# Moving the layer-0 attention norm gain from the split input-projection weights onto the transposed activations

A Trainium2 kernel in raw Bass, reviewed for correctness before it was run.

## The reference

~~~python
import math
import jax, jax.numpy as jnp
from jax import lax
import numpy as np
D_MODEL = 1024
BATCH = 1
SEQ = 256
DEPTH = 2
CHUNK = 64
Q_BLOCK = 128
ROPE_THETA = 10000.0
EPS = 1e-6
A_HEADS = 4
A_HEAD_DIM = 64
A_V_DIM = 2 * A_HEAD_DIM
B_HEADS = 8
B_KV_HEADS = 2
B_HEAD_DIM = 64
WINDOW = 128
WINDOW_CHUNKS = WINDOW // CHUNK
A_Q = A_HEADS * 2 * A_HEAD_DIM
A_K = A_HEADS * 2 * A_HEAD_DIM
A_V = A_HEADS * A_V_DIM
B_Q = B_HEADS * B_HEAD_DIM
B_K = B_KV_HEADS * B_HEAD_DIM
B_V = B_KV_HEADS * B_HEAD_DIM
L0_IN = A_Q + A_K + A_V + B_Q + B_K + B_V
L0_OUT = A_V + B_Q
L0_SPLIT = (A_Q, A_Q + A_K, A_Q + A_K + A_V, A_Q + A_K + A_V + B_Q,
            A_Q + A_K + A_V + B_Q + B_K)
C_HEADS = 16
C_Q_RANK = 256
C_KV_RANK = 128
C_NOPE = 64
C_ROPE = 32
C_V = 64
C_QK = C_NOPE + C_ROPE
C_IN = C_Q_RANK + C_KV_RANK + C_ROPE
C_OUT = C_HEADS * C_V
D_FF = 2816
N_EXPERTS = 8
TOP_K = 2
D_FF_EXPERT = 3584
kernel_name = "hybrid_diff_swa_mla_moe_trunk"
def rms_norm(x, g):
    xf = x.astype(jnp.float32)
    y = xf * lax.rsqrt(jnp.mean(xf * xf, axis=-1, keepdims=True) + EPS)
    return (y * g.astype(jnp.float32)).astype(x.dtype)
def rope_tables(seq, dim):
    pos = jnp.arange(seq, dtype=jnp.float32)
    inv = ROPE_THETA ** (-jnp.arange(0, dim, 2, dtype=jnp.float32) / dim)
    ang = pos[:, None] * inv[None, :]
    return jnp.cos(ang), jnp.sin(ang)
def apply_rope(x, cos, sin):
    shape = (1, cos.shape[0]) + (1,) * (x.ndim - 3) + (cos.shape[1],)
    c = cos.reshape(shape).astype(x.dtype)
    s = sin.reshape(shape).astype(x.dtype)
    x1, x2 = jnp.split(x, 2, axis=-1)
    return jnp.concatenate([x1 * c - x2 * s, x2 * c + x1 * s], axis=-1)
def to_blocks(x):
    nb = x.shape[1] // Q_BLOCK
    x = x.reshape((x.shape[0], nb, Q_BLOCK) + x.shape[2:])
    return jnp.moveaxis(x, 1, 0)
def from_blocks(y):
    y = jnp.moveaxis(y, 0, 1)
    return y.reshape((y.shape[0], y.shape[1] * y.shape[2]) + y.shape[3:])
def chunk_causal_mask(block_idx, seq):
    q_chunk = (block_idx * Q_BLOCK + jnp.arange(Q_BLOCK)) // CHUNK
    k_chunk = jnp.arange(seq) // CHUNK
    return k_chunk[None, :] <= q_chunk[:, None]
def masked_softmax(s, mask):
    return jax.nn.softmax(jnp.where(mask, s, -jnp.inf), axis=-1)
def diff_attention(q, k, v, lam):
    scale = A_HEAD_DIM ** -0.5
    seq = k.shape[1]
    nb = seq // Q_BLOCK
    def one_block(args):
        b, qb = args
        s = jnp.einsum('bqhmd,bkhmd->bhmqk', qb, k).astype(jnp.float32) * scale
        p = masked_softmax(s, chunk_causal_mask(b, seq))
        w = p[:, :, 0] - lam * p[:, :, 1]
        return jnp.einsum('bhqk,bkhd->bqhd', w.astype(v.dtype), v)
    return from_blocks(lax.map(one_block, (jnp.arange(nb), to_blocks(q))))
def swa_sink_attention(q, k, v, sinks):
    B, S, _, D = q.shape
    nb = S // Q_BLOCK
    G = B_HEADS // B_KV_HEADS
    scale = B_HEAD_DIM ** -0.5
    qb = q.reshape(B, nb, Q_BLOCK, B_KV_HEADS, G, D)
    def band(t):
        tp = jnp.pad(t, ((0, 0), (Q_BLOCK, 0), (0, 0), (0, 0)))
        tb = tp.reshape(B, nb + 1, Q_BLOCK, B_KV_HEADS, D)
        return jnp.concatenate([tb[:, :-1], tb[:, 1:]], axis=2)
    kb, vb = band(k), band(v)
    q_pos = jnp.arange(S).reshape(nb, Q_BLOCK)
    k_pos = jnp.arange(nb)[:, None] * Q_BLOCK - Q_BLOCK + jnp.arange(2 * Q_BLOCK)[None, :]
    qc = (q_pos // CHUNK)[:, :, None]
    kc = (k_pos // CHUNK)[:, None, :]
    mask = (k_pos >= 0)[:, None, :] & (kc <= qc) & (kc >= qc - WINDOW_CHUNKS)
    s = jnp.einsum('bnqhgd,bnkhd->bnhgqk', qb, kb).astype(jnp.float32) * scale
    s = jnp.where(mask[None, :, None, None], s, -jnp.inf)
    sink = sinks.astype(jnp.float32).reshape(1, 1, B_KV_HEADS, G, 1, 1)
    m = jnp.maximum(jnp.max(s, axis=-1, keepdims=True), sink)
    e = jnp.exp(s - m)
    p = e / (jnp.sum(e, axis=-1, keepdims=True) + jnp.exp(sink - m))
    out = jnp.einsum('bnhgqk,bnkhd->bnqhgd', p.astype(v.dtype), vb)
    return out.reshape(B, S, B_HEADS, D)
def dense_chunk_causal_attention(q, k, v, scale):
    seq = k.shape[1]
    nb = seq // Q_BLOCK
    def one_block(args):
        b, qb = args
        s = jnp.einsum('bqhd,bkhd->bhqk', qb, k).astype(jnp.float32) * scale
        p = masked_softmax(s, chunk_causal_mask(b, seq))
        return jnp.einsum('bhqk,bkhd->bqhd', p.astype(v.dtype), v)
    return from_blocks(lax.map(one_block, (jnp.arange(nb), to_blocks(q))))
def hybrid_a_b_mixer(h, w_in, a_q_norm, a_k_norm, a_lambda, a_subln,
                     b_q_norm, b_k_norm, b_sinks, w_out, cos, sin, layer):
    B, S, _ = h.shape
    z = h @ w_in
    aq, ak, av, bq, bk, bv = jnp.split(z, L0_SPLIT, axis=-1)
    aq = apply_rope(rms_norm(aq.reshape(B, S, A_HEADS, 2, A_HEAD_DIM), a_q_norm), cos, sin)
    ak = apply_rope(rms_norm(ak.reshape(B, S, A_HEADS, 2, A_HEAD_DIM), a_k_norm), cos, sin)
    av = av.reshape(B, S, A_HEADS, A_V_DIM)
    lam_init = 0.8 - 0.6 * math.exp(-0.3 * layer)
    lf = a_lambda.astype(jnp.float32)
    lam = jnp.exp(jnp.sum(lf[0] * lf[1])) - jnp.exp(jnp.sum(lf[2] * lf[3])) + lam_init
    a_out = diff_attention(aq, ak, av, lam)
    a_out = rms_norm(a_out, a_subln) * (1.0 - lam_init)
    bq = apply_rope(rms_norm(bq.reshape(B, S, B_HEADS, B_HEAD_DIM), b_q_norm), cos, sin)
    bk = apply_rope(rms_norm(bk.reshape(B, S, B_KV_HEADS, B_HEAD_DIM), b_k_norm), cos, sin)
    bv = bv.reshape(B, S, B_KV_HEADS, B_HEAD_DIM)
    b_out = swa_sink_attention(bq, bk, bv, b_sinks)
    merged = jnp.concatenate([a_out.reshape(B, S, A_V), b_out.reshape(B, S, B_Q)], axis=-1)
    return merged @ w_out
def mla_mixer(h, w_in, q_lora_norm, kv_lora_norm, w_uq, w_ukv, q_norm, k_norm,
              w_out, cos, sin):
    B, S, _ = h.shape
    z = h @ w_in
    c_q, c_kv, k_rope = jnp.split(z, (C_Q_RANK, C_Q_RANK + C_KV_RANK), axis=-1)
    c_q = rms_norm(c_q, q_lora_norm)
    c_kv = rms_norm(c_kv, kv_lora_norm)
    q = (c_q @ w_uq).reshape(B, S, C_HEADS, C_QK)
    kv = (c_kv @ w_ukv).reshape(B, S, C_HEADS, C_NOPE + C_V)
    k_nope, v = jnp.split(kv, (C_NOPE,), axis=-1)
    k_r = jnp.broadcast_to(k_rope[:, :, None, :], (B, S, C_HEADS, C_ROPE))
    k = jnp.concatenate([k_nope, k_r], axis=-1)
    q = rms_norm(q, q_norm)
    k = rms_norm(k, k_norm)
    q = jnp.concatenate([q[..., :C_NOPE], apply_rope(q[..., C_NOPE:], cos, sin)], axis=-1)
    k = jnp.concatenate([k[..., :C_NOPE], apply_rope(k[..., C_NOPE:], cos, sin)], axis=-1)
    out = dense_chunk_causal_attention(q, k, v, C_QK ** -0.5)
    return out.reshape(B, S, C_OUT) @ w_out
def swiglu(h, w_gu, w_down):
    g, u = jnp.split(h @ w_gu, 2, axis=-1)
    return (jax.nn.silu(g) * u) @ w_down
def moe_swiglu(h, w_router, w_gu, w_down):
    logits = (h @ w_router).astype(jnp.float32)
    vals, idx = lax.top_k(logits, TOP_K)
    gates = jax.nn.softmax(vals, axis=-1)
    combine = jnp.sum(jax.nn.one_hot(idx, N_EXPERTS, dtype=jnp.float32) * gates[..., None], axis=-2)
    y = jnp.zeros_like(h)
    for e in range(N_EXPERTS):
        y = y + combine[..., e:e + 1].astype(h.dtype) * swiglu(h, w_gu[e], w_down[e])
    return y
def setup_inputs(seed: int = 0) -> dict:
    key = jax.random.key(seed)
    ks = jax.random.split(key, 32)
    def w(k, shape, fan_in):
        return jax.random.normal(k, shape, jnp.float32) * fan_in ** -0.5
    def gain(k, n):
        return 1.0 + 0.05 * jax.random.normal(k, (n,), jnp.float32)
    return {
        "x": jax.random.normal(ks[0], (BATCH, SEQ, D_MODEL), jnp.float32),
        "l0_norm_attn": gain(ks[1], D_MODEL),
        "l0_w_in": w(ks[2], (D_MODEL, L0_IN), D_MODEL),
        "l0_a_q_norm": gain(ks[3], A_HEAD_DIM),
        "l0_a_k_norm": gain(ks[4], A_HEAD_DIM),
        "l0_a_lambda": 0.1 * jax.random.normal(ks[5], (4, A_HEAD_DIM), jnp.float32),
        "l0_a_subln": gain(ks[6], A_V_DIM),
        "l0_b_q_norm": gain(ks[7], B_HEAD_DIM),
        "l0_b_k_norm": gain(ks[8], B_HEAD_DIM),
        "l0_b_sinks": 0.5 * jax.random.normal(ks[9], (B_HEADS,), jnp.float32),
        "l0_w_out": w(ks[10], (L0_OUT, D_MODEL), L0_OUT),
        "l0_norm_ffn": gain(ks[11], D_MODEL),
        "l0_ffn_w_gu": w(ks[12], (D_MODEL, 2 * D_FF), D_MODEL),
        "l0_ffn_w_down": w(ks[13], (D_FF, D_MODEL), D_FF),
        "l1_norm_attn": gain(ks[14], D_MODEL),
        "l1_c_w_in": w(ks[15], (D_MODEL, C_IN), D_MODEL),
        "l1_c_q_lora_norm": gain(ks[16], C_Q_RANK),
        "l1_c_kv_lora_norm": gain(ks[17], C_KV_RANK),
        "l1_c_w_uq": w(ks[18], (C_Q_RANK, C_HEADS * C_QK), C_Q_RANK),
        "l1_c_w_ukv": w(ks[19], (C_KV_RANK, C_HEADS * (C_NOPE + C_V)), C_KV_RANK),
        "l1_c_q_norm": gain(ks[20], C_QK),
        "l1_c_k_norm": gain(ks[21], C_QK),
        "l1_c_w_out": w(ks[22], (C_OUT, D_MODEL), C_OUT),
        "l1_norm_ffn": gain(ks[23], D_MODEL),
        "l1_router": w(ks[24], (D_MODEL, N_EXPERTS), D_MODEL),
        "l1_exp_w_gu": w(ks[25], (N_EXPERTS, D_MODEL, 2 * D_FF_EXPERT), D_MODEL),
        "l1_exp_w_down": w(ks[26], (N_EXPERTS, D_FF_EXPERT, D_MODEL), D_FF_EXPERT),
    }
def reference(x, l0_norm_attn, l0_w_in, l0_a_q_norm, l0_a_k_norm, l0_a_lambda, l0_a_subln,
              l0_b_q_norm, l0_b_k_norm, l0_b_sinks, l0_w_out, l0_norm_ffn, l0_ffn_w_gu,
              l0_ffn_w_down, l1_norm_attn, l1_c_w_in, l1_c_q_lora_norm, l1_c_kv_lora_norm,
              l1_c_w_uq, l1_c_w_ukv, l1_c_q_norm, l1_c_k_norm, l1_c_w_out, l1_norm_ffn,
              l1_router, l1_exp_w_gu, l1_exp_w_down):
    seq = x.shape[1]
    cos64, sin64 = rope_tables(seq, A_HEAD_DIM)
    cos32, sin32 = rope_tables(seq, C_ROPE)
    for layer in range(DEPTH):
        if layer % 2 == 0:
            h = rms_norm(x, l0_norm_attn)
            x = x + hybrid_a_b_mixer(h, l0_w_in, l0_a_q_norm, l0_a_k_norm, l0_a_lambda,
                                     l0_a_subln, l0_b_q_norm, l0_b_k_norm, l0_b_sinks,
                                     l0_w_out, cos64, sin64, layer)
            h = rms_norm(x, l0_norm_ffn)
            x = x + swiglu(h, l0_ffn_w_gu, l0_ffn_w_down)
        else:
            h = rms_norm(x, l1_norm_attn)
            x = x + mla_mixer(h, l1_c_w_in, l1_c_q_lora_norm, l1_c_kv_lora_norm, l1_c_w_uq,
                              l1_c_w_ukv, l1_c_q_norm, l1_c_k_norm, l1_c_w_out, cos32, sin32)
            h = rms_norm(x, l1_norm_ffn)
            x = x + moe_swiglu(h, l1_router, l1_exp_w_gu, l1_exp_w_down)
    return x
_drawn_inputs = setup_inputs
def setup_inputs(seed=0):
    import zlib
    import numpy as np
    out = dict(_drawn_inputs(seed))
    spreads = {}
    factors = {'l0_b_q_norm': 4.691,
     'l0_b_k_norm': 4.711,
     'l0_b_sinks': 8.0,
     'l1_c_q_lora_norm': 3.955,
     'l1_c_kv_lora_norm': 3.08,
     'l1_c_q_norm': 8.0,
     'l1_c_k_norm': 4.146}
    for name, (base, spread) in spreads.items():
        noise = np.random.default_rng([zlib.crc32(name.encode()), seed]).standard_normal(out[name].shape)
        drawn = base * np.exp(spread * noise) if base else spread * noise
        out[name] = __import__('jax').numpy.asarray(drawn.astype(out[name].dtype))
    for name, factor in factors.items():
        out[name] = (out[name] * factor).astype(out[name].dtype)
    return out
~~~

## The kernel before

This version passed the check below.

Parts that the change does not touch are left out, as marked.

~~~python
import math
import numpy as np
import concourse.bass as bass
from concourse import mybir
from contextlib import ExitStack
P = 128
D = 1024
SEQ = 256
NT = SEQ // P
KC = D // P
CHUNK = 64
EPS = 1e-6
A_HEADS, A_MAPS, HD, A_VD = 4, 2, 64, 128
B_HEADS, B_KV = 8, 2
ZA_Q, ZA_K, ZA_V = 0, 512, 1024
ZB_Q, ZB_K, ZB_V = 1536, 2048, 2176
L0_IN = 2304
N_QK_A, N_QK_B = 16, 10
C_HEADS, C_NOPE, C_ROPE, C_V = 16, 64, 32, 64
C_QK = C_NOPE + C_ROPE
C_QR, C_KVR = 256, 128
C_IN = C_QR + C_KVR + C_ROPE
FF = 2816
NE, FFE = 8, 3584
LAM_INIT = 0.8 - 0.6 * math.exp(-0.3 * 0)
NEG = -1.0e30
COLS = 512
RING = 6
SLOTS = 3
PIECE = 2048
# ... lines 31 to 39 left out
LATE = SLOTS
IN0_HEADS = (8, 2, 8, 8)
IN0 = dense_pieces("w_in0", D, L0_IN, IN0_ORDER)
IN0 = [("w_in0", IN0_ORDER[0], c0, c1, COLS) for c0, c1 in ((0, 1), (1, 2), (2, 4), (4, 6), (6, 8))] + IN0[2:]
OUT0 = dense_pieces("w_out0", D, D)
IN1 = dense_pieces("w_in1", D, C_IN)
UQ = dense_pieces("w_uq", C_QR, C_HEADS * C_QK)
UKV = [("w_ukv", 0, 0, 1, 2048)]
OUT1 = dense_pieces("w_out1", D, D)
def ffn_pieces():
# ... lines 50 to 52 left out
    for k, w in chunks:
        step = PIECE // w
        for kind in ("ffn_g", "ffn_u"):
            out += [(kind, k, c, c + step, w) for c in range(0, KC, step)]
        if k:
            out += down(k - 1, COLS)
    return out + down(*chunks[-1])
FFN = ffn_pieces()
FFN_CHUNKS = -(-FF // COLS)
def transposes_act(k, c1):
    return k + 1 < FFN_CHUNKS and c1 == (2 if k + 2 == FFN_CHUNKS else 4)
GROUP = 32
SETS = 3
CHUNKS_DN = 4
# ... lines 67 to 74 left out
EXP = expert_order()
NU = len(EXP)
HOMES = 15
LOOP_HOMES = 14
NG = 3
CAP = NG * GROUP
GROUPS_AT = (3, 2, 3, 3, 2, 3, 3, 2)
RANK_AT = (4, 0, 1, 5, 2, 3, 6)
PASSES = 3
# ... lines 84 to 86 left out
TRANSFERS = [1] * NU
SLOT0 = [GROUP * sum(GROUPS_AT[:i]) for i in range(NE + 1)]
RUNS = ((0, 1), (1, 2), (2, 4), (4, 5), (5, 7), (7, 8))
BLOCK0 = (0, 128, 256, 384, 512, 608, SLOT0[NE])
SCATTER_AT = {2: 0, 3: 1, 5: 2, 6: 3, 7: 4}
MARKS = NT * len(RUNS)
GATHER_AT = {0: (1, 3), 2: (3, 5), 4: (5, 7), 6: (7, 8)}
GATHERS = {0: (0, 1)} | {i0: (i0, i1) for i0, i1 in GATHER_AT.values()}
# ... lines 95 to 109 left out
GU_BANKS = ((0, 1, 2), (6, 0, 1), (0, 1, 2), (0, 1, 2))
# ... lines 111 to 123 left out
STREAM = IN0 + OUT0 + FFN + IN1 + UKV + UQ + OUT1
FILL = (3, 3, 3, 3, 1)
SCAT_BANKS = (3, 4, 5, 7)
ADD_BANKS = (3, 4, 5, 7)
LAST_BANKS = (0, 1, 2, 6)
SLAB = 16512
HI_AHEAD = (3, 4, 6)
LO_AHEAD = (5, 6)
U0 = len(STREAM)
HOME_OF = [14] + [(U0 - RING + i) % RING for i in range(RING)]
for _i in range(SLOTS):
    HOME_OF += [RING + (U0 - SLOTS + _i) % SLOTS, RING + SLOTS + (U0 - SLOTS + _i) % SLOTS]
HOME_OF += [12, 13]
assert len(HOME_OF) == HOMES and len(set(HOME_OF)) == HOMES
def first(pieces):
    return STREAM.index(pieces[0])
def piece_floats(piece):
    return PIECE if piece[0].startswith("ffn_d") else (piece[3] - piece[2]) * piece[4]
X_NORM0, X_MERGE0, X_NORM1 = 0, 4, 8
X_FFN = 12
X_NORM2 = X_FFN + NT * FFN_CHUNKS
X_LORA = X_NORM2 + 4
X_MERGE1 = X_LORA + 2
X_NORM3 = X_MERGE1 + 4
X_ACT = NT * FFN_CHUNKS
MAIN_LANDED = [sum(TRANSFERS[k % NU] for k in range(h, NE * NU, HOMES)) for h in range(HOMES)]
F_OUT0, F_UP, F_FFN, F_IN1, F_UKV, F_UQ, F_OUT1 = 1, 2, 3, 6, 7, 8, 9
GAIN_AT = {"w_in0": 0, "ffn_g": KC, "ffn_u": KC, "w_in1": 2 * KC, "w_uq": 4 * KC, "w_ukv": 4 * KC + 2}
G_MOE, N_GAINS = 3 * KC, 4 * KC + 3
def piece_halves(u):
    name, _, c0, c1, w = STREAM[u]
    n = piece_floats(STREAM[u])
    if name not in GAIN_AT:
        return ((0, n // 2, None),), ((n // 2, n, None),)
    g = GAIN_AT[name] + c0
    if c1 - c0 == 1:
        m = n // 2 if n == PIECE else n
        return tuple(((o, o + m, g),) for o in range(0, n, m))
    mid = (c1 - c0) // 2
    return tuple(tuple(((c - c0) * w, (c - c0 + 1) * w, g + c - c0) for c in part)
                 for part in (range(c0, c0 + mid), range(c0 + mid, c1)))
def half_of(u, o):
    return 2 * u + 2 if len(piece_halves(u)) == 1 or o >= piece_halves(u)[1][0][0] else 2 * u + 1
R_NORM0, R_QK0, R_SUB, R_NORM1, R_NORM2, R_LORA, R_KQ1, R_NORM3 = 0, 2, 10, 12, 14, 16, 18, 22
R_COLS = [1, 1] + [n for n in IN0_HEADS for _ in range(NT)] + [4, 4, 1, 1, 1, 1, 2, 2, 16, 16, 16, 16, 1, 1]
R_OFF = [sum(R_COLS[:i]) for i in range(len(R_COLS))]
def build(nc, A):
    f32, f32r, i32 = mybir.dt.float32, mybir.dt.float32r, mybir.dt.int32
    ALU, ACT, AX = mybir.AluOpType, mybir.ActivationFunctionType, mybir.AxisListType
    ctx = ExitStack()
    with ctx:
        def sb(name, shape, dt=f32):
            return ctx.enter_context(nc.sbuf_tensor(name, shape, dt))
        def sem(name):
            return ctx.enter_context(nc.semaphore(name))
# ... lines 179 to 186 left out
        h = sb("h_tok", [P, NT, D])
        hT_hi = placed("hT_hi", [P, KC, SEQ], f32r, 12)
        hT_lo = placed("hT_lo", [P, KC, SEQ], f32r, 13)
        aT_hi = placed("aT_hi", [P, 4, SEQ], f32r, 14)
        aT_lo = placed("aT_lo", [P, 4, SEQ], f32r, 14.5)
# ... lines 192 to 202 left out
        rw_gained = sb("rw_gained", [P, KC, GROUP])
        gains = sb("gains", [P, N_GAINS])
        ffn_scale = sb("ffn_scale", [P, NT, 2])
        nmax = sb("nmax", [1, 1])
# ... lines 207 to 262 left out
        PS = ctx.enter_context(nc.psum_tensor("PS", [P, 8, COLS], f32))
# ... lines 264 to 502 left out
        def _(a):
# ... lines 504 to 508 left out
            def split_piece(u, n):
                a.wait_ge(ring_loaded[u % RING], 16 * (u // RING + 1))
                if u >= SLOTS:
                    a.wait_ge(used, u - SLOTS + 1)
                halves = piece_halves(u)
                for half in halves:
                    for o0, o1, g in half:
                        hi, src = w_hi[:, u % SLOTS, o0:o1], ring[:, u % RING, o0:o1]
                        if g is None:
                            ins = a.activation(hi, src, ACT.Copy)
                        else:
                            ins = a.activation(hi, src, ACT.Copy, scale=gains[:, g:g + 1])
                    ins.then_inc(hi_ready, 3 - len(halves))
            def split_ahead(u):
                v = u + SLOTS
                if v < U0:
                    split_piece(v, piece_floats(STREAM[v]))
            def after(u, task=None):
                if task is not None:
                    a.wait_ge(used, u + 1)
                    task()
                split_ahead(u)
            def split_bank(i, dst, src):
                a.wait_ge(transposed, i + 1)
                a.activation(dst, src, ACT.Copy).then_inc(hi_split, 1)
            def split_half(i, t, g, b):
                split_bank(i, hT_hi[:, 4 * g:4 * g + 4, t * P:(t + 1) * P], bank(b).rearrange("p (c n) -> p c n", c=4))
            def norm_square(r, t, out):
                a.activation(out, x[:, t, :], ACT.Square,
                             accum_out=stat[:, R_OFF[r + t]:R_OFF[r + t] + 1]).then_inc(squared, 1)
            def attention(s0, kind, ahead, i0):
                def exps(i):
                    t, j = i // 4, i % 4
                    nk = P * (t + 1)
                    a.wait_ge(bias_ready, s0 // 2 + i + 1)
                    if i >= 2:
                        a.wait_ge(probs_transposed, s0 + 2 * i - 2)
                    sm = small[:, i % 2, :]
                    if kind == "AB" and j >= 2:
                        a.activation(sm[:, 16:20], sm[:, 12:16], ACT.Exp)
                    for s in range(2):
                        for m in range(2):
                            o, c = 2 * m + s, 4 * j + 2 * s + m
                            ins = a.activation(probs[:, i % 2, s, m, 0:nk],
                                               bank(6 * (i % 2) + m)[:, s * SEQ:s * SEQ + nk], ACT.Exp,
                                               bias=sm[:, 4 + o:5 + o], scale=q_scale[:, 0, t, c:c + 1],
                                               accum_out=sm[:, 8 + o:9 + o])
                        ins.then_inc(exp_done, 1)
                def copy_probs(j):
                    t, p = j // 8, j % 8
                    nb = (t + 1) * (1 if kind == "AB" and p < 4 else 2)
                    a.wait_ge(probs_transposed, s0 + j + 1)
                    if j >= 2:
                        a.wait_ge(pv_done, s0 + j - 1)
                    a.activation(probsT[:, j % 2, 0:nb, :],
                                 bank(2 + j % 2)[:, 0:nb * P].rearrange("p (b n) -> p b n", b=nb),
                                 ACT.Copy).then_inc(probsT_ready, 1)
                    if kind == "AB" and p == 5:
                        a.wait_ge(pv_done, s0 + 8 * t + 4)
                        for hd in range(A_HEADS):
                            c = R_OFF[R_SUB + t] + hd
                            ins = a.activation(h[:, t, hd * P:(hd + 1) * P], bank(4)[:, hd * P:(hd + 1) * P],
                                               ACT.Square, accum_out=stat[:, c:c + 1])
                        ins.then_inc(squared, 1)
                exps(0)
                exps(1)
                for j in range(8):
                    copy_probs(2 * j)
                    copy_probs(2 * j + 1)
                    if j + 2 < 8:
                        exps(j + 2)
                    if j in HI_AHEAD:
                        split_ahead(ahead[HI_AHEAD.index(j)])
                    if j == 4:
                        split_half(i0, 0, 0, 5)
                    if j == 5:
                        split_half(i0 + 1, 0, 1, 1)
                split_half(i0 + 2, 1, 0, 4)
                split_half(i0 + 3, 1, 1, 5)
            a.dma_start(ident[:, :], A["ident"]).then_inc(ident_loaded, 16)
            a.dma_start(gains[:, :], A["gains"]).then_inc(gains_loaded, 16)
            split_half(X_NORM0, 0, 0, 0)
            split_half(X_NORM0 + 1, 1, 0, 2)
            a.wait_ge(gains_loaded, 16)
            for u in range(3):
                split_piece(u, piece_floats(STREAM[u]))
            split_half(X_NORM0 + 2, 0, 1, 1)
            split_half(X_NORM0 + 3, 1, 1, 3)
            split_ahead(0)
            split_ahead(1)
            for t in range(NT):
                norm_square(R_NORM0, t, h[:, t, :])
            def evacuate(dst, b, scale):
                a.activation(dst, b, ACT.Copy, scale=scale).then_inc(evacuated, 1)
            for i, (_, n, c0, c1, w) in enumerate(IN0):
                def task():
                    q = IN0_ORDER.index(n)
                    for t in range(NT):
                        if q == 0:
                            a.wait_ge(rstd_ready, R_NORM0 + t + 1)
                        dst, src = z[:, t, n * COLS:n * COLS + w], bank((4 + 2 * q + t) % 8)[:, 0:w]
                        if n * COLS == ZB_Q:
                            dst = dst.rearrange("p (s m d) -> p m s d", s=4, m=2)
                            src = src.rearrange("p (m s d) -> p m s d", s=4, m=2)
                        evacuate(dst, src, stat[:, R_OFF[R_NORM0 + t]:R_OFF[R_NORM0 + t] + 1])
                    if q < 4:
                        a.wait_ge(evacuated, 2 * q + 2)
                        for t in range(NT):
                            if q:
                                a.wait_ge(ms_ready, R_QK0 + 2 * (q - 1) + t + 1)
                            m = IN0_HEADS[q] * HD
                            a.activation(sq[:, t * COLS:t * COLS + m], z[:, t, n * COLS:n * COLS + m], ACT.Square)\
                                .then_inc(squared, 1)
                    if q == 1:
                        a.wait_ge(lam_exp, 1)
# ... lines 624 to 629 left out
            def copy_heads(i, dst, b):
                a.wait_ge(qk_transposed, i + 1)
                a.activation(dst, b, ACT.Copy).then_inc(qkT_ready, 1)
            for t in range(NT):
                for g in range(0, 4, 2):
# ... lines 635 to 650 left out
            for i, (name, k, c0, c1, w) in enumerate(FFN):
                def exps():
                    for t in range(NT):
                        if k >= 1:
                            a.wait_ge(act_ready, 2 * k)
                        else:
                            a.wait_ge(ffn_scaled, t + 1)
                        a.activation(sig[:, t, 0:w], bank(t)[:, 0:w], ACT.Tanh, scale=ffn_scale[:, t, 0:1])\
                            .then_inc(sig_ready, 1)
                def split_act(kk, ww):
# ... lines 661 to 664 left out
                def acts():
                    if name == "ffn_u":
                        split_act(0, w)
                    else:
                        split_act(k + 1, min(COLS, FF - (k + 1) * COLS))
                if name == "ffn_g" and c1 == KC:
                    after(f0 + i, exps)
                elif (name == "ffn_u" and c1 == KC and k == 0) or \
                        (name == "ffn_d" and transposes_act(k, c1)):
                    after(f0 + i, acts)
# ... lines 675 to 682 left out
            for t in range(NT):
# ... lines 684 to 689 left out
                evacuate(z1[:, t, :], bank(4 + t)[:, 0:C_IN], stat[:, o:o + 1])
                split_bank(X_LORA + t, hT_hi[:, 0:3, t * P:(t + 1) * P],
                           bank(6 + t)[:, 0:3 * P].rearrange("p (c n) -> p c n", c=3))
                a.wait_ge(evacuated, 11 + t)
# ... lines 694 to 700 left out
            for t in range(NT):
# ... lines 702 to 708 left out
                for n in range(4):
                    src = bank(4 * t + n).rearrange("p (s n) -> p s n", n=C_NOPE + C_V)
                    a.activation(kb[:, 4 * n:4 * n + 4, 0:C_NOPE], src[:, :, 0:C_NOPE], ACT.Copy,
                                 scale=stat[:, o + 1:o + 2]).then_inc(k_ready, 1)
                a.wait_ge(k_ready, 4 * t + 4)
                if t:
# ... lines 715 to 719 left out
            def query_copies(t):
# ... lines 721 to 726 left out
                for n in range(3):
                    a.activation(q1[t][:, n * COLS:(n + 1) * COLS], bank(4 * t + n), ACT.Copy,
                                 scale=stat[:, o:o + 1]).then_inc(q_evac, 1)
            def query_squares(t):
                a.wait_ge(q_evac, 3 * t + 3)
# ... lines 732 to 761 left out
            for g in range(2):
                a.wait_ge(transposed, X_NORM3 + 2 * g + 1)
                a.activation(x_cols[:, 4 * g:4 * g + 4, 0:P], bank(g).rearrange("p (c n) -> p c n", c=4), ACT.Copy)\
                    .then_inc(x_copied, 1)
                a.wait_ge(x_updated, 11 + g)
                norm_square(R_NORM3, g, h[:, g, :])
            for t in range(NT):
                o = R_OFF[R_NORM3 + t]
                a.wait_ge(rstd_ready, R_NORM3 + t + 1)
                a.activation(h[:, t, :], x[:, t, :], ACT.Copy, scale=stat[:, o:o + 1]).then_inc(h_ready, 1)
            a.wait_ge(router_step, 1)
            a.activation(rt[:, 0:16], rt[:, 16:32], ACT.Exp).then_inc(logit_exp, 1)
            def copy_tokens(i0):
# ... lines 775 to 778 left out
                for q, b in enumerate(banks):
                    a.wait_ge(gathered, gathered_through(i0) - len(banks) + q + 1)
                    for j in range(per_bank):
                        c = per_bank * q + j
                        a.activation(xT[:, c, :], bank(b)[:, j * n:(j + 1) * n], ACT.Copy,
                                     scale=gains[:, G_MOE + c:G_MOE + c + 1]).then_inc(xT_ready, 1)
            def copy_tokens_loop(p, i, e=None):
                xT = tokens_in[:, 0:KC * CAP].rearrange("p (c n) -> p c n", c=KC)
                for b in range(2):
                    a.wait_ge(gathered, per(gathered_through(NE) + 2 * (NE * (p - 1) + i) + b + 1, e, 2))
                    for j in range(4):
                        c = 4 * b + j
                        a.activation(xT[:, c, :], bank(b)[:, j * CAP:(j + 1) * CAP], ACT.Copy,
                                     scale=gains[:, G_MOE + c:G_MOE + c + 1]).then_inc(xT_ready, 1)
            def copy_scatters():
                for q, (b, blocks, n) in enumerate(((3, (0, 2), P), (4, (2, 4), P), (5, (4, 5), 96), (5, (5, 6), 64))):
                    a.wait_ge(scat_transposed, min(q, 2) + 1)
                    o = 256 * (blocks[0] % 2)
                    a.activation(scatT_blocks[0:n, blocks[0]:blocks[1], :],
                                 bank(b)[0:n, o:o + 256 * (blocks[1] - blocks[0])]
                                 .rearrange("p (b n) -> p b n", n=256), ACT.Copy).then_inc(scat_ready, 1)
            def copy_scatters_loop(p):
                for b in range(4):
                    a.wait_ge(scat_transposed, 3 + 4 * (p - 1) + b + 1)
                    a.activation(scatT_all[0:CAP, 2 * b:2 * b + 2, :],
                                 bank(SCAT_BANKS[b])[0:CAP, :].rearrange("p (e n) -> p e n", e=2), ACT.Copy)\
                        .then_inc(scat_ready, 1)
            def expert(p, i, e, ng, last):
# ... lines 807 to 814 left out
                for k in range(SETS):
                    for g in range(ng):
                        set_done(k, g, EXP.index(("gu", k, KC - 1)))
                        a.activation(gate[0:64, g, :], PS[0:64, GU_BANKS[k][g], :], ACT.Tanh, scale=0.5)\
                            .then_inc(gate_ready, 1)
                    if k == 0 and p == 0 and i == 1:
                        copy_scatters()
                    if k == 0 and p:
                        a.wait_ge(scattered, per(scatters_before(p, i) + 4, e, 4))
                        a.wait_ge(scat_ready, 4 * p + 4)
                        a.activation(scatT[0:CAP, :], scatT_all[0:CAP, bass.ds(e, 1) if not isinstance(e, int) else
                                                                slice(e, e + 1), :]
                                     .rearrange("p e n -> p (e n)"), ACT.Copy).then_inc(scatT_ready, 1)
                for g in range(ng):
                    set_done(SETS, g, EXP.index(("gu", SETS, KC // 2 - 1)))
                    a.activation(gate[0:64, g, :], PS[64:P, GU_BANKS[SETS][g], :], ACT.Copy).then_inc(odd_copied, 1)
                for g in range(ng):
                    a.wait_ge(set3_added, per(gb + g + 1, e, NG))
                    a.activation(aux[0:GROUP, g, :], gate[0:GROUP, g, :], ACT.Tanh, scale=0.5).then_inc(gate_ready, 1)
                if p == 0 and i in GATHER_AT:
                    copy_tokens(i + 1)
                elif p and not last:
                    copy_tokens_loop(p, i + 1, e)
                for g in range(ng):
                    if g < ng - 1:
                        a.wait_ge(y_summed, per(gb - NE * p - i + g + 1, e, NG - 1))
                    else:
                        a.wait_ge(used, per(ub + NU, e, NU))
                    a.activation(aux[0:64, g, :], PS[64:P, 3 + g, :], ACT.Copy).then_inc(y_odd, 1)
            copy_tokens(0)
            for i in range(NE):
# ... lines 846 to 856 left out
        def _(v):
# ... lines 858 to 862 left out
            def split_part(u, k):
                halves = piece_halves(u)
                v.wait_ge(hi_ready, 2 * u + (k + 1 if len(halves) == 2 else 2))
                for o0, o1, g in halves[k]:
                    lo, src = w_lo[:, u % SLOTS, o0:o1], ring[:, u % RING, o0:o1]
                    hi = w_hi[:, u % SLOTS, o0:o1].bitcast(f32)
                    if g is None:
                        ins = v.tensor_tensor(lo, src, hi, ALU.subtract)
                    else:
                        ins = v.scalar_tensor_tensor(out=lo, in0=src, scalar=gains[:, g:g + 1], in1=hi,
                                                     op0=ALU.mult, op1=ALU.subtract)
                ins.then_inc(lo_ready, 3 - len(halves))
            def split_piece(u, n):
                for k in range(len(piece_halves(u))):
                    split_part(u, k)
            def split_ahead(u):
                w = u + SLOTS
                if w < U0:
                    split_piece(w, piece_floats(STREAM[w]))
            def after(u, task=None):
                if task is not None:
                    v.wait_ge(used, u + 1)
                    task()
                split_ahead(u)
            def split_bank(i, dst, hi, src):
                v.wait_ge(hi_split, i + 1)
                v.tensor_tensor(dst, src, hi.bitcast(f32), ALU.subtract).then_inc(lo_split, 1)
            def split_half(i, t, g, b):
                s = (slice(None), slice(4 * g, 4 * g + 4), slice(t * P, (t + 1) * P))
                split_bank(i, hT_lo[s], hT_hi[s], bank(b).rearrange("p (c n) -> p c n", c=4))
            def mean_square(r, inv, cols=None):
                s = stat[:, R_OFF[r]:R_OFF[r] + R_COLS[r]]
                v.tensor_scalar(s, s, inv, EPS, ALU.mult, ALU.add).then_inc(ms_ready, 1)
            def norm_mean(r, nsq, t):
                v.wait_ge(squared, nsq + t + 1)
                mean_square(r + t, 1.0 / D)
            def rotate(zt, nh, width, lead, half, cos, sin):
                s = zt.rearrange("p (s n) -> p s n", n=width)
                tmp = rope_tmp[:, 0:nh * 2 * half].rearrange("p (s n) -> p s n", n=2 * half)
                link(v.tensor_tensor(tmp[:, :, 0:half], s[:, :, lead + half:lead + 2 * half],
                                     bc(sin[:, 0:half], 1, nh), ALU.mult))
                link(v.tensor_tensor(tmp[:, :, half:2 * half], s[:, :, lead:lead + half],
                                     bc(sin[:, half:2 * half], 1, nh), ALU.mult))
                link(v.tensor_tensor(s, s, bc(cos, 1, nh), ALU.mult))
                return v.tensor_tensor(s[:, :, lead:], s[:, :, lead:], tmp, ALU.add)
            def query_scale(t, c0, r, nh, scale):
                s = stat[:, R_OFF[r]:R_OFF[r] + nh]
                link(v.tensor_scalar(q_scale[:, 0, t, c0:c0 + nh], s, scale, None, ALU.mult))
                link(v.tensor_scalar(q_scale[:, 1, t, c0:c0 + nh], s, -scale, None, ALU.mult))
            def attention(s0, kind, ahead, i0):
                def front(i):
                    t, j = i // 4, i % 4
                    nk = P * (t + 1)
                    b = 6 * (i % 2)
                    sc = PS[:, b:b + 2, :].rearrange("p m (s n) -> p m s n", s=2)
                    fields = small[:, i % 2, :].rearrange("p (f m s) -> p f m s", m=2, s=2)
                    scale = q_scale[:, 1, t, 4 * j:4 * j + 4].rearrange("p (s m) -> p m s", s=2)
                    v.wait_ge(scored, s0 // 2 + i + 1)
                    ins = v.memset(sc[0:CHUNK, :, :, nk - CHUNK:nk], NEG)
                    if kind == "AB" and j >= 2:
# ... lines 923 to 926 left out
                        link(v.tensor_reduce(fields[:, 0], sc[:, :, :, 0:nk], AX.X, ALU.max))
                        link(v.tensor_tensor(fields[:, 5], fields[:, 0], scale, ALU.mult))
                        link(v.tensor_tensor(fields[:, 1], fields[:, 5], sink_of(1, j), ALU.min))
                        v.tensor_tensor(fields[:, 3], fields[:, 1], sink_of(0, j), ALU.add)\
                            .then_inc(bias_ready, 1)
                    else:
                        link(ins)
                        link(v.tensor_reduce(fields[:, 0], sc[:, :, :, 0:nk], AX.X, ALU.max))
                        v.tensor_tensor(fields[:, 1], fields[:, 0], scale, ALU.mult).then_inc(bias_ready, 1)
                def sink_of(k, j):
                    return sinks[:, k, :].rearrange("p (m s) -> p m s", m=2)[:, :, 2 * j - 4:2 * j - 2]
# ... lines 938 to 988 left out
                        split_half(i0, 0, 0, 5)
                    if j == 6:
                        split_half(i0 + 1, 0, 1, 1)
                    if j in LO_AHEAD:
                        split_ahead(ahead[LO_AHEAD.index(j)])
                    if j % 4 == (2 if kind == "C" else 3):
                        final(j // 4, 0)
                    if j % 4 == 3:
                        final(j // 4, 1)
                split_half(i0 + 2, 1, 0, 4)
                split_half(i0 + 3, 1, 1, 5)
                split_ahead(ahead[2])
            def add_residual(t, n, b):
                xs = x[:, t, n * COLS:(n + 1) * COLS]
                v.tensor_tensor(xs, xs, b, ALU.add).then_inc(x_updated, 1)
            def residual(pieces, k, between):
                u0 = first(pieces)
                v.wait_ge(early_out, 1 if pieces is OUT0 else 2)
                add_residual(0, 0, bank(0))
                after(u0)
                after(u0 + 1, lambda: add_residual(1, 0, bank(6)))
                between()
                v.wait_ge(first_tile, k)
                add_residual(0, 1, bank(1))
                v.wait_ge(used, u0 + len(pieces))
                add_residual(1, 1, bank(7))
            v.memset(idle, 0.0).then_inc(idle_set, 1)
            split_half(X_NORM0, 0, 0, 0)
            split_half(X_NORM0 + 1, 1, 0, 2)
            for u in range(3):
                split_piece(u, piece_floats(STREAM[u]))
            split_half(X_NORM0 + 2, 0, 1, 1)
            split_half(X_NORM0 + 3, 1, 1, 3)
            split_ahead(0)
            split_ahead(1)
            for t in range(NT):
                norm_mean(R_NORM0, 0, t)
            tables = (2, 3, 0, 1)
            def early_values():
                v.wait_ge(early_loaded, 48)
                link(v.tensor_scalar(subln[:, :], subln[:, :], 1.0 - LAM_INIT, None, ALU.mult))
                link(v.tensor_scalar(sinks[:, 1, :], sinks[:, 0, :], -1.0, None, ALU.mult))
                v.wait_ge(padded, 1)
                link(v.tensor_tensor(rw_gained[:, :, 0:NE], rw[:, :, :], bc(gains[:, G_MOE:G_MOE + KC], 2, NE), ALU.mult))
                v.wait_ge(tab_in, 16 * 7)
                link(v.tensor_tensor(rope_tmp[:, 0:HD], raw_lam[:, 0, :], raw_lam[:, 1, :], ALU.mult))
                link(v.tensor_tensor(rope_tmp[:, HD:2 * HD], raw_lam[:, 2, :], raw_lam[:, 3, :], ALU.mult))
                v.tensor_reduce(lam[:, 0:2], rope_tmp[:, 0:2 * HD].rearrange("p (k n) -> p k n", k=2), AX.X, ALU.add)\
                    .then_inc(lam_exp, 1)
                v.wait_ge(lam_exp, 1)
                v.wait_ge(tabs_built, 1)
            def chunk_heads(t, q):
                n = IN0_ORDER[q]
                return z[:, t, n * COLS:n * COLS + IN0_HEADS[q] * HD]
            for i, (_, n, c0, c1, w) in enumerate(IN0):
                def task():
                    q = IN0_ORDER.index(n)
                    if q == 4:
                        return
                    nh = IN0_HEADS[q]
# ... lines 1049 to 1081 left out
            v.wait_ge(lam_exp, 2)
            link(v.tensor_tensor(lam[:, 4:5], lam[:, 3:4], lam[:, 2:3], ALU.subtract))
            link(v.tensor_scalar(lam[:, 4:5], lam[:, 4:5], -LAM_INIT, None, ALU.add))
            attention(0, "AB", range(len(IN0) - LATE, len(IN0)), X_MERGE0)
# ... lines 1086 to 1104 left out
            for i, (name, k, c0, c1, w) in enumerate(FFN):
# ... lines 1106 to 1117 left out
                def split_act(kk, ww):
                    nj = ww // P
                    for t in range(NT):
                        s = (slice(None), slice(0, nj), slice(t * P, (t + 1) * P))
                        split_bank(X_FFN + 2 * kk + t, aT_lo[s], aT_hi[s],
                                   bank(2 + t)[:, 0:ww].rearrange("p (j n) -> p j n", j=nj))
                def acts():
                    split_act(k + 1, min(COLS, FF - (k + 1) * COLS))
                if name == "ffn_u" and c1 == KC and k:
                    after(f0 + i, silus)
                elif name == "ffn_u" and c1 == KC:
                    first_silus()
                    split_act(0, w)
                    split_ahead(f0 + i)
                elif name == "ffn_d" and transposes_act(k, c1):
                    after(f0 + i, acts)
                elif name == "ffn_u" and k == 0:
                    first_gates()
                    split_ahead(f0 + i)
# ... lines 1137 to 1234 left out
            L = rt[:, 32:48]
# ... lines 1236 to 1247 left out
            v.tensor_tensor(rt[:, 16:32].rearrange("p (t e) -> p t e", t=NT), Lt, bc(rt[:, 48:50], 2, NE),
                            ALU.subtract).then_inc(router_step, 1)
            gt = rt[:, 64:192].rearrange("p (t e f) -> p t e f", t=NT, e=NE)
            eq = rt[:, 256:384].rearrange("p (t e f) -> p t e f", t=NT, e=NE)
# ... lines 1252 to 1307 left out
            M = NE - 1
# ... lines 1309 to 1410 left out
            with v.If(most > 0):
                for p in range(1, PASSES):
                    v.wait_ge(stored, 64 * p)
                    v.memset(y_exp, 0.0).then_inc(y_ready, 1)
                    if p == 1:
                        v.tensor_tensor(sorted_te, sorted_te, bc(caps, 1, NT), ALU.subtract).then_inc(router_step, 1)
                    else:
                        v.tensor_scalar(sorted_slot, sorted_slot, -float(CAP), None, ALU.add).then_inc(router_step, 1)
# ... lines 1419 to 1425 left out
        def _(pe):
# ... lines 1427 to 1462 left out
            def attention(s0, kind, pieces, i0, between=None):
# ... lines 1464 to 1496 left out
                def values(i):
# ... lines 1498 to 1501 left out
                    if i == 12:
                        pe.wait_ge(lo_split, i0 + 1)
                    maps = 1 if kind == "AB" and p < 4 else 2
                    for m in range(maps):
# ... lines 1506 to 1548 left out
                chunk_products(u0, 0, bank(0), 2, 4)
                pe.wait_ge(lo_split, i0 + 2)
                chunk_products(u0 + 1, 0, bank(0), 4, 8).then_inc(early_out, 1)
            pe.wait_ge(idle_set, 1)
# ... lines 1553 to 1561 left out
            def ready0(i, n, c0, t):
                k = 2 * IN0_ORDER.index(n) + t
                if k < NT:
                    pe.wait_ge(lo_split, X_NORM0 + t + 1 + (2 if c0 >= KC // 2 else 0))
                if k >= 8 and c0 == 0:
                    pe.wait_ge(evacuated, k - 7)
# ... lines 1568 to 1586 left out
            def rest_of_out(pieces, i0, updated, banks):
                u0 = first(pieces)
                for i in range(2):
                    pe.wait_ge(lo_split, i0 + 3 + i)
                    piece_products(u0 + i, 1, bank(6)).then_inc(used, 1)
                piece_products(u0 + 2, 0, bank(1))
# ... lines 1593 to 1598 left out
            def second_half1(t):
                pe.wait_ge(x_updated, 3 + t)
                pe.wait_ge(lo_split, X_NORM1 + t + 1)
                transpose_half(x, t, 1, 2 + t)
            def transpose_act(k, t, w):
# ... lines 1604 to 1607 left out
            for i, (name, k, c0, c1, w) in enumerate(FFN):
                u = f0 + i
                s = u % SLOTS
                for t in range(NT):
                    if i == 0:
                        second_half1(t)
                        pe.wait_ge(lo_split, X_NORM1 + t + 1)
                    elif i == 1:
                        pe.wait_ge(lo_split, X_NORM1 + NT + t + 1)
                    if name in ("ffn_g", "ffn_u"):
                        if name == "ffn_g" and c0 == 0 and k == 1 and t == 1:
# ... lines 1619 to 1621 left out
                        if name == "ffn_u" and c0 == 0 and k >= 1:
                            pe.wait_ge(lo_split, X_FFN + 2 * k + t - 1)
                        out = bank(t if name == "ffn_g" else 2 + t)[:, 0:w]
                        for c in range(c0, c1):
# ... lines 1626 to 1629 left out
                    else:
                        if c0 == 0:
                            pe.wait_ge(lo_split, X_FFN + 2 * k + t + 1)
                        last = k == FFN_CHUNKS - 1
                        for n in range(2):
# ... lines 1635 to 1655 left out
            u = first(IN1)
            pe.wait_ge(lo_split, X_NORM2 + 1)
            piece_products(u, 0, bank(4)[:, 0:C_IN])
            for g in range(2):
                pe.wait_ge(x_updated, 7 + g)
                transpose_half(x, 1, g, 2 + g)
            pe.wait_ge(lo_split, X_NORM2 + 2)
            piece_products(u + 1, 0, bank(4)[:, 0:C_IN]).then_inc(first_tile, 1)
            pe.wait_ge(lo_split, X_NORM2 + 3)
            piece_products(u, 1, bank(5)[:, 0:C_IN]).then_inc(used, 1)
            def transpose_lora(t):
# ... lines 1667 to 1670 left out
            transpose_lora(0)
            pe.wait_ge(lo_split, X_NORM2 + 4)
            piece_products(u + 1, 1, bank(5)[:, 0:C_IN]).then_inc(used, 1)
            u = first(UKV)
            for t in range(NT):
                if t:
                    pe.wait_ge(lo_split, X_LORA + NT)
                else:
                    pe.wait_ge(lo_split, X_LORA + 1)
                for n in range(4):
                    if t == 0 and n == 2:
# ... lines 1682 to 1907 left out
_INS = ["x", "l0_a_q_norm", "l0_a_k_norm", "l0_a_lambda", "l0_a_subln", "l0_b_q_norm", "l0_b_k_norm", "l0_b_sinks",
# ... lines 1909 to 1959 left out
def kernel(**inputs):
# ... lines 1961 to 1971 left out
    for name, arr in data.items():
        arrays[f"in_{name}"] = arr
        A[name] = nc.dram_tensor(f"in_{name}", arr.shape, mybir.dt.from_np(arr.dtype), kind="ExternalInput").ap()
    A["out"] = nc.dram_tensor("out_0", data["x"].shape, mybir.dt.float32, kind="ExternalOutput").ap()
# ... lines 1976 to 1979 left out
~~~

## The change

The gain of the first RMS norm was multiplied into every `w_in0` weight piece while the piece was split into its high and low float32r parts. The change applies it once to the transposed tokens instead: a new `gained_half` on the Scalar engine writes `hT_hi` scaled by a per-partition gain column, and its counterpart on the Vector engine forms the low part as gain times the value minus the high part. `w_in0` leaves `GAIN_AT`, so its pieces take the plain copy-and-subtract split. The product is mathematically the same, with less gain work on the weight stream.

~~~diff
--- before.py
+++ after.py
@@ -147,9 +147,9 @@
 X_NORM3 = X_MERGE1 + 4
 X_ACT = NT * FFN_CHUNKS
 MAIN_LANDED = [sum(TRANSFERS[k % NU] for k in range(h, NE * NU, HOMES)) for h in range(HOMES)]
 F_OUT0, F_UP, F_FFN, F_IN1, F_UKV, F_UQ, F_OUT1 = 1, 2, 3, 6, 7, 8, 9
-GAIN_AT = {"w_in0": 0, "ffn_g": KC, "ffn_u": KC, "w_in1": 2 * KC, "w_uq": 4 * KC, "w_ukv": 4 * KC + 2}
+GAIN_AT = {"ffn_g": KC, "ffn_u": KC, "w_in1": 2 * KC, "w_uq": 4 * KC, "w_ukv": 4 * KC + 2}
 G_MOE, N_GAINS = 3 * KC, 4 * KC + 3
 def piece_halves(u):
     name, _, c0, c1, w = STREAM[u]
     n = piece_floats(STREAM[u])
@@ -532,8 +532,14 @@
                 a.wait_ge(transposed, i + 1)
                 a.activation(dst, src, ACT.Copy).then_inc(hi_split, 1)
             def split_half(i, t, g, b):
                 split_bank(i, hT_hi[:, 4 * g:4 * g + 4, t * P:(t + 1) * P], bank(b).rearrange("p (c n) -> p c n", c=4))
+            def gained_half(t, g, b):
+                a.wait_ge(transposed, X_NORM0 + 2 * g + t + 1)
+                for c in range(4 * g, 4 * g + 4):
+                    ins = a.activation(hT_hi[:, c, t * P:(t + 1) * P], bank(b)[:, (c % 4) * P:(c % 4 + 1) * P], ACT.Copy,
+                                       scale=gains[:, c:c + 1])
+                ins.then_inc(hi_split, 1)
             def norm_square(r, t, out):
                 a.activation(out, x[:, t, :], ACT.Square,
                              accum_out=stat[:, R_OFF[r + t]:R_OFF[r + t] + 1]).then_inc(squared, 1)
             def attention(s0, kind, ahead, i0):
@@ -586,15 +592,15 @@
                 split_half(i0 + 2, 1, 0, 4)
                 split_half(i0 + 3, 1, 1, 5)
             a.dma_start(ident[:, :], A["ident"]).then_inc(ident_loaded, 16)
             a.dma_start(gains[:, :], A["gains"]).then_inc(gains_loaded, 16)
-            split_half(X_NORM0, 0, 0, 0)
-            split_half(X_NORM0 + 1, 1, 0, 2)
             a.wait_ge(gains_loaded, 16)
+            gained_half(0, 0, 0)
+            gained_half(1, 0, 2)
             for u in range(3):
                 split_piece(u, piece_floats(STREAM[u]))
-            split_half(X_NORM0 + 2, 0, 1, 1)
-            split_half(X_NORM0 + 3, 1, 1, 3)
+            gained_half(0, 1, 1)
+            gained_half(1, 1, 3)
             split_ahead(0)
             split_ahead(1)
             for t in range(NT):
                 norm_square(R_NORM0, t, h[:, t, :])
@@ -889,8 +895,16 @@
                 v.tensor_tensor(dst, src, hi.bitcast(f32), ALU.subtract).then_inc(lo_split, 1)
             def split_half(i, t, g, b):
                 s = (slice(None), slice(4 * g, 4 * g + 4), slice(t * P, (t + 1) * P))
                 split_bank(i, hT_lo[s], hT_hi[s], bank(b).rearrange("p (c n) -> p c n", c=4))
+            def gained_half(t, g, b):
+                v.wait_ge(hi_split, X_NORM0 + 2 * g + t + 1)
+                for c in range(4 * g, 4 * g + 4):
+                    s = (slice(None), c, slice(t * P, (t + 1) * P))
+                    ins = v.scalar_tensor_tensor(out=hT_lo[s], in0=bank(b)[:, (c % 4) * P:(c % 4 + 1) * P],
+                                                 scalar=gains[:, c:c + 1], in1=hT_hi[s].bitcast(f32),
+                                                 op0=ALU.mult, op1=ALU.subtract)
+                ins.then_inc(lo_split, 1)
             def mean_square(r, inv, cols=None):
                 s = stat[:, R_OFF[r]:R_OFF[r] + R_COLS[r]]
                 v.tensor_scalar(s, s, inv, EPS, ALU.mult, ALU.add).then_inc(ms_ready, 1)
             def norm_mean(r, nsq, t):
@@ -1012,14 +1026,14 @@
                 add_residual(0, 1, bank(1))
                 v.wait_ge(used, u0 + len(pieces))
                 add_residual(1, 1, bank(7))
             v.memset(idle, 0.0).then_inc(idle_set, 1)
-            split_half(X_NORM0, 0, 0, 0)
-            split_half(X_NORM0 + 1, 1, 0, 2)
+            gained_half(0, 0, 0)
+            gained_half(1, 0, 2)
             for u in range(3):
                 split_piece(u, piece_floats(STREAM[u]))
-            split_half(X_NORM0 + 2, 0, 1, 1)
-            split_half(X_NORM0 + 3, 1, 1, 3)
+            gained_half(0, 1, 1)
+            gained_half(1, 1, 3)
             split_ahead(0)
             split_ahead(1)
             for t in range(NT):
                 norm_mean(R_NORM0, 0, t)
~~~

## The check

The check is the build for the chip, then a run in the instruction-level simulator with its race detector on. The run must end, and the outputs must be finite and agree with the reference within bounds. The ways it can end:

A. it passes
B. a data race: two accesses to the same memory (SBUF, PSUM or DRAM) that nothing orders, a PSUM bank conflict among them
C. a semaphore race: a wait that different increments can meet, or an increment or clear that is not ordered with a wait and can change what the wait sees
D. deadlock or hang: instructions wait on each other for ever, whether the build finds the cycle, the simulator stops, or the run times out
E. NaN or inf turns up in an output or on the way
F. wrong values: finite, but they differ from the reference by more than the check allows
G. a read of memory that was never written or still holds another tile's data, or an access out of bounds
H. the build refuses the kernel: no space, an operand or instruction that the hardware rules do not allow, or a check of the builder such as low-precision accumulation
I. the chip stops the program with an error

## The review, before the run

**Gain layout and numerics.** Partition p of transposed chunk c holds feature 128c+p, the same contraction index a `w_in0` row had. `gains[:, c:c + 1]` with base 0 is therefore the right column. The high part is `x*g` rounded to float32r and the low part is `x*g - hi`. The row scale is still applied at `evacuate`, and `norm_square` reads `x`, not `hT`. Safe.

**Gains load.** `a.wait_ge(gains_loaded, 16)` now precedes the first `gained_half`. The Vector engine reads `gains` only after `hi_split`, which Scalar raises after that wait. Safe, and no cycle arises because the DMA is already issued.

**hi_split and lo_split.** Each `gained_half` increments once, on its last of four instructions. The order (0,0), (1,0), (0,1), (1,1) gives thresholds 1, 2, 3, 4 from `X_NORM0 + 2 * g + t + 1`, as before. Incrementing only on the last of a run on one engine is already the practice in `split_piece`.

**PSUM banks 0, 2, 1, 3.** Scalar reads after `transposed`, and Vector reads the same bank only after `hi_split`. PE reuse is gated by `lo_split` as before. No new collision.

**Operands.** `scalar_tensor_tensor` has one PSUM tensor input, one SBUF tensor and an SBUF pointer scalar, all starting at partition 0. Slices are [128,128] on both sides. Legal.

**Piece halves.** This is the place that deserves the least trust. `GAIN_AT` does more than choose a gain, because membership also decides where `piece_halves` cuts a piece. `IN0` begins with `(0, 1), (1, 2), (2, 4), (4, 6), (6, 8)`, 512 columns wide, so u=0 and u=1 are single chunks with n=512.

- Before: `m = n // 2 if n == PIECE else n` gave one part (0,512). `then_inc(..., 3 - len(halves))` added 2 at once, and `half_of` returned 2u+2.
- After: `name not in GAIN_AT` gives (0,256) and (256,512). Each part increments by 1, and `half_of(u, 0)` tests `0 >= 256`, which is false, so it returns 2u+1.

The single chunk starts at offset 0, and its matmul reads all 512 columns of `w_hi` and `w_lo`. For u=0, PE would pass at `lo_ready` 1. Vector has then written only `w_lo[:, 0, 0:256]`, and the `hi_ready` 1 it consumed covers only `w_hi[:, 0, 0:256]`. Columns 256:512 of both arrays are still being written, or not yet written, with nothing ordering those writes before the PE read. The same holds for u=1 with `lo_ready` 3.

The PE lines that call `half_of` are not shown. Its one-part branch could only serve these two pieces, so it was evidently called for them, and the `>=` comparison fits a chunk's start offset. No earlier PE wait closes the gap: `ready0` waits for `lo_split` 1, which Vector raises before `split_piece(0)` starts.

Other pieces are safe. Two-chunk pieces cut at 512, four-chunk pieces at 1024, and the 256-wide eight-chunk piece at 1024, all chunk boundaries and the same as before. `OUT0` and `ffn_d` were already outside `GAIN_AT`. `w_ukv` still cuts at 1024, between 512-column blocks.

**Count totals.** Each piece still adds 2 to `hi_ready` and 2 to `lo_ready`, and `split_part` waits 2u+1 then 2u+2. There is no deadlock and no drift for later pieces.

**How it would show.** The race detector should report the PE read against the Scalar or Vector write of the second half. Slot 0 has not been written by an earlier piece, so an uninitialised read is the alternative symptom.

Chances: A 11%, B 77%, C 2%, D 1%, E 2%, F 2%, G 4%, H 1%, I 0%.
Forecast: B.

## The result

The version failed with a data race.

~~~text
RaceCondition: Single-core race (core 0)
READ(w_hi_50) without proper synchronization with prior op WRITE(w_hi_50) which is Activation instruction #12, but this READ is only synchronized with Activation instructions through #11.
Prior Instruction I-6099 : ACT Activation out=[dt.float32r@w_hi_50_set+256:[[6144, 128], [1, 256]]] in=[dt.float32@ring_49_set+256:[[12288, 128], [1, 256]], 0, 1, 0] func=ActivationFunctionType.Copy  update:S[hi_ready]++1
Current Instruction I-10165 :  PE Matmult wait:S[lo_ready]>=1 out=[dt.float32@PS_set+2048:[[4096, 128], [1, 512]]] in=[dt.float32r@w_hi_50_set:[[6144, 128], [1, 512]], dt.float32r@hT_hi_53_set:[[2048, 128], [1, 128]]] start_tensor_calc=True stop_tensor_calc=False tile_size=(128, 128) tile_position=(0, 0) 
~~~

## The repair

A later version passed the same check. Against the failing version:

~~~diff
--- before.py
+++ after.py
@@ -147,18 +147,20 @@
 X_NORM3 = X_MERGE1 + 4
 X_ACT = NT * FFN_CHUNKS
 MAIN_LANDED = [sum(TRANSFERS[k % NU] for k in range(h, NE * NU, HOMES)) for h in range(HOMES)]
 F_OUT0, F_UP, F_FFN, F_IN1, F_UKV, F_UQ, F_OUT1 = 1, 2, 3, 6, 7, 8, 9
 GAIN_AT = {"ffn_g": KC, "ffn_u": KC, "w_in1": 2 * KC, "w_uq": 4 * KC, "w_ukv": 4 * KC + 2}
 G_MOE, N_GAINS = 3 * KC, 4 * KC + 3
 def piece_halves(u):
     name, _, c0, c1, w = STREAM[u]
     n = piece_floats(STREAM[u])
+    if name not in GAIN_AT and n == COLS:
+        return (((0, n, None),),)
     if name not in GAIN_AT:
         return ((0, n // 2, None),), ((n // 2, n, None),)
     g = GAIN_AT[name] + c0
     if c1 - c0 == 1:
         m = n // 2 if n == PIECE else n
         return tuple(((o, o + m, g),) for o in range(0, n, m))
     mid = (c1 - c0) // 2
     return tuple(tuple(((c - c0) * w, (c - c0 + 1) * w, g + c - c0) for c in part)
                  for part in (range(c0, c0 + mid), range(c0 + mid, c1)))
~~~

## Why

The fault comes from removing `"w_in0": 0` from `GAIN_AT`. That table supplies gain offsets, but `piece_halves` also uses membership in it to decide how a piece is cut into separately signalled parts.

The first two pieces of `IN0` are the chunks `(0, 1)` and `(1, 2)`, each 512 columns wide, so `n` is 512. Before the change they reached `m = n // 2 if n == PIECE else n`. With `PIECE` at 2048 that gave one part, (0, 512). After the change they take `return ((0, n // 2, None),), ((n // 2, n, None),)`, which gives (0, 256) and (256, 512).

Two consequences follow for u=0:

- `ins.then_inc(hi_ready, 3 - len(halves))` adds 1 per part instead of 2 once. The matching line for `lo_ready` does the same.
- `half_of(0, 0)` no longer has a single part, and `o >= piece_halves(u)[1][0][0]` is 0 >= 256, which is false. It returns 2·0+1 = 1 where it returned 2 before.

The order of events is then this:

1. Scalar copies columns 0:256 of `w_hi` slot 0 and raises `hi_ready` to 1.
2. `split_part(0, 0)` on Vector waits for `hi_ready` 1, writes columns 0:256 of `w_lo` and raises `lo_ready` to 1.
3. PE waits for `lo_ready` 1 and reads 512 columns.

Scalar's copy of columns 256:512 comes after the only `hi_ready` increment in that chain, so nothing orders it before the PE read.

The message matches item by item. The write is `w_hi_50_set+256` with 256 columns, from `ring_49_set+256`. With 2048 floats per slot, that is slot 0 of both buffers. The Matmult carries `wait:S[lo_ready]>=1`, reads `[1, 512]` from `w_hi_50_set`, and writes at PSUM offset 2048. That offset is bank 4, which `bank((4 + 2 * q + t) % 8)` gives for q=0, t=0. "Synchronized with Activation instructions through #11" means PE is ordered after the first half and not after #12, the second.

The repair adds two lines: `if name not in GAIN_AT and n == COLS:` and `return (((0, n, None),),)`. Such a piece is one part again. Scalar adds 2 to `hi_ready` after all 512 columns, `split_part` waits for 2u+2, Vector adds 2 to `lo_ready`, and `half_of` returns 2u+2. PE's wait then follows both complete writes. This is a real ordering and restores the signalling used before the change, so it cures the fault. The printed diff between the failing and the repaired version holds nothing else; `gained_half` and the new position of the `gains_loaded` wait stay as they were, and they passed.

By the same arithmetic, columns 256:512 of `w_lo` for u=0 and both arrays for u=1 would also be unordered. The tool reported one conflict, so those are not confirmed by a run. The message does not say whether the values read in that run were already correct. The repaired version passed with the other `w_in0` pieces still on the new two-part path.

## On a chip

Yes, it could do harm: the Trainium skill's page on the big picture says engines run in parallel and synchronise only through semaphores, and here no semaphore holds PE back until the second halves of `w_hi` and `w_lo` are written. PE could multiply with unwritten or partly written columns 256:512 and give wrong projections without an error. Whether PE would actually arrive early on a chip was not run.

## The review in hindsight

The review was right in both letter and cause. The deciding step was to treat `GAIN_AT` as an input to `piece_halves` and evaluate it for the 512-column pieces at the head of `IN0`: one part before, two after, with `half_of(u, 0)` falling from 2u+2 to 2u+1. It then set that threshold against the 512 columns the matmul reads. The tool printed exactly the predicted wait, `lo_ready` 1, and the predicted unordered write, columns 256:512 of `w_hi` slot 0.

One link was inferred: that PE uses `half_of` for these pieces, because the calling lines are not printed. The review said so and gave its grounds, and the Matmult's `wait:S[lo_ready]>=1` bears it out. Checking that both semaphores still total 2 per piece was also useful, since it ruled out a deadlock over those two counts and left an early pass as the likely failure.

## What to carry to other kernels

When a name is removed from a table, look at every use of the table: here membership chose both a gain and the way a piece was cut and signalled. For each piece that changes path, compare the range covered at the consumer's wait value with the range the consumer reads. Unchanged totals of increments do not show safety, because one increment of two can release a reader that needs both. Work the smallest or irregular pieces by hand, since a cut that falls on a chunk boundary for large pieces can fall inside the only chunk of a small one.
